# A change to a kernel

A Trainium2 kernel in raw Bass. Each change is traced through the code before it is run; then its result is given, and at the end why.

## The inputs

From the reference program:

~~~python
D_MODEL = 1024
BATCH = 1
SEQ = 1024
DEPTH = 1
DEC_BATCH = 1
DEC_SEQ = 64
PAST_LEN = 128
CHUNK = 64
HEAD_DIM = 64
MIX_WIDTH = D_MODEL
W_A = MIX_WIDTH // 2
W_B = MIX_WIDTH - W_A
H_A = W_A // HEAD_DIM
H_B = W_B // HEAD_DIM
N_PREV_CHUNKS = 8
BAND_CHUNKS = N_PREV_CHUNKS + 1
BAND_PAST = N_PREV_CHUNKS * CHUNK
REL_CLIP = 128
N_REL = 2 * REL_CLIP + 1
Q_BLOCK = 128
N_GROUPS = 4
EXPERTS_PER_GROUP = 8
N_EXPERTS = N_GROUPS * EXPERTS_PER_GROUP
TOP_K_IN_GROUP = 2
D_EXPERT = D_MODEL // 4
IN_COLS = 3 * W_A + H_A + 3 * W_B
SPLITS = (W_A, 2 * W_A, 3 * W_A, 3 * W_A + H_A, 3 * W_A + H_A + W_B, 3 * W_A + H_A + 2 * W_B)
N_MOD = 6
RMS_EPS = 1e-6
ATTN_SCALE = HEAD_DIM ** -0.5
FORGET_BIAS_INIT = 3.0
kernel_name = 'hymba_fox_chunkband_hmoe_stream_step'
~~~

## The kernel

This version passes the check below. Parts that the changes do not touch are left out, as marked.

~~~python
from contextlib import ExitStack
import concourse.bass as bass
from concourse import mybir
F32 = mybir.dt.float32
F32R = mybir.dt.float32r
I32 = mybir.dt.int32
ALU = mybir.AluOpType
ACT = mybir.ActivationFunctionType
AX = mybir.AxisListType
P = 128
D = 1024
NC = D // P
SEQ, DEC, PAST = 1024, 64, 128
NT = SEQ // P
TOK = SEQ + DEC
HD = 64
PAIRS = 4
UNITS = 2 * (NT + 1)
KEYS = SEQ + PAST + DEC
BAND_TILES = 5
BAND = BAND_TILES * P
NG, EPG, NE = 4, 8, 32
NR = NG + NE
DE = 256
# ... lines 25 to 38 stand in the diff
SCALE = HD ** -0.5
EPS = 1e-6
NEG = -1e30 / SCALE
FAR = 1 << 20
BIG = 1e38
V_C, V_BADA, V_NMIX, V_ONORM, V_NFFN, V_END = 0, 16, 64, 72, 80, 88
K_ID, K_ONES = 0, P
K_PRIG = 2 * P
K_PRIE = K_PRIG + NG
K_BASE = K_PRIE + NE
# ... lines 49 to 57 stand in the diff
SH1, SC1, G1, SH2, SC2, G2 = range(6)
HALVES = 12
GROUP = 32
# ... lines 61 to 67 left out
def rows_of(t):
    return DEC if isinstance(t, int) and t == NT else P
# ... lines 70 to 76 left out
def rep(ap, dim, n):
    a = ap.unsqueeze(dim)
    shape = list(a.shape)
    shape[dim] = n
    return a.to_broadcast(shape)
class Scope:
# ... lines 83 to 85 left out
    def sb(self, name, shape, dt=F32):
        return self.ctx.enter_context(self.nc.sbuf_tensor(f"{self.name}_{name}_sb", shape, dt))
    def ps(self, name, shape, dt=F32):
        return self.ctx.enter_context(self.nc.psum_tensor(f"{self.name}_{name}_ps", shape, dt))
    def sem(self, name):
        self.sems.append(self.ctx.enter_context(self.nc.semaphore(f"{self.name}_{name}_sem")))
        return self.sems[-1]
class Own:
    def __init__(self, eng, sem, base=0):
        self.eng, self.sem, self.base, self.n = eng, sem, base, 0
    def __call__(self, ins, wait=True):
        ins.then_inc(self.sem, 1)
        self.n += 1
        if wait:
            self.eng.wait_ge(self.sem, self.base + self.n)
def build(nc, a, o):
    with ExitStack() as ctx:
        keep = Scope(nc, ctx, "keep")
        consts = keep.sb("consts", [P, K_END])
# ... lines 105 to 110 left out
        k = dict(
            waited=waited,
            consts=consts, vecs=vecs, mod=mod, rows_all=rows_all,
            w_out_ld=keep.sem("w_out_ld"), gates_ld=keep.sem("gates_ld"),
            forget=nc.dram_tensor("forget_bias", (8, KEYS), F32, kind="Internal").ap(),
            h2=nc.dram_tensor("h2_rows", (TOK, D), F32, kind="Internal").ap(),
            lists=nc.dram_tensor("lists", (LISTS, 4), I32, kind="Internal").ap(),
# ... lines 118 to 122 left out
        def place(name, at, shape, dt=F32):
# ... lines 124 to 146 left out
                attention(nc, Scope(nc, c, "att"), a, o, k, hT, w_split)
        with ExitStack() as c:
# ... lines 149 to 157 stand in the diff
                return nc.alloc_sbuf_tensor_at(name, shape, dt, offset=late + FLOAT * at)
            k["a_gu"] = place_late("a_gu", 0, [P, SLOTS, NC, 2 * DE])
            k["b_gu"][0] = place_late("b_gu0", SLOTS * GU, [P, NC, 2 * DE])
            k["first_rows"] = place_late("first_rows", 0, [P, SLOTS * GU // D, D])
            k["mix_oT"] = [[place_late(f"mix_oT_{n}{j}", GU + (2 * m + j) * D, [P, NC, P], F32R) for j in range(2)]
# ... lines 163 to 173 left out
def modulation_rows(pe, w, sc, out):
    parts = P // GROUP
    for kc in range(NC):
        first = GROUP * (kc % parts)
        ins = pe.matmul(out[first:first + GROUP, :], sc[:, kc, :], w[:, kc, :], start=(kc < parts), stop=(kc >= NC - parts))
    return ins
def modulate_in(nc, s, a, o, k, hT, w_split):
    consts, vecs, mod, wide = k["consts"], k["vecs"], k["mod"], k["wide"]
    h_hi, h_lo = hT
    TILES = NT + 1
# ... lines 184 to 222 left out
    def _(sp):
# ... lines 224 to 229 left out
        sp.dma_start(consts[:, :], a["consts"][:, 0:K_END]).then_inc(c_ld, 16)
# ... lines 231 to 247 left out
        entries = k["lists"].rearrange("(p n) c -> p (n c)", p=P)
        sp.dma_start(entries[:, 0:D], far).then_inc(k["far_stored"], 16)
        sp.dma_start(entries[:, D:LISTS // P * 4], far[:, 0:LISTS // P * 4 - D]).then_inc(k["far_stored"], 16)
# ... lines 251 to 397 left out
        own = Own(dve, own_dve)
# ... lines 399 to 462 left out
    first = n % PAIRS * P + (512 if banded(n) else 0)
# ... lines 464 to 467 left out
    first = max(0, t - BAND_TILES + 1) if band else 0
# ... lines 469 to 472 left out
TILES = NT + 1
# ... lines 474 to 479 left out
def attention(nc, s, a, o, k, hT, w_parts):
    consts, rows_all, vecs, mod = k["consts"], k["rows_all"], k["vecs"], k["mod"]
# ... lines 482 to 535 left out
        s.sem(n) for n in ("gates_stored", "wo_ld", "wo_upper", "wo_split", "wo_stored"))
    o_ready, oT_out, back_ready, rden_done, o_out = (
        s.sem(n) for n in ("o_ready", "oT_out", "back_ready", "rden_done", "o_out"))
# ... lines 539 to 541 left out
        blocks = len(keys[n][at])
# ... lines 543 to 550 left out
        first = SEQ - prompt.shape[0]
        begin, end = max(lo, first), min(hi, SEQ)
        cols = slice(n % PAIRS * P, n % PAIRS * P + P)
# ... lines 554 to 563 left out
        for at in range(TILES):
# ... lines 565 to 579 left out
        return at, rows_of(at), kb, sum(b[1] for b in kb), TILES * n + at
# ... lines 581 to 596 left out
        def group(n):
            return "b" if banded(n) else "a"
# ... lines 599 to 672 left out
        for sem in k["past"]:
# ... lines 674 to 767 left out
        own = Own(pool, norm_own)
# ... lines 769 to 955 left out
        last = None
# ... lines 957 to 1104 left out
    def _(act):
# ... lines 1106 to 1125 left out
        def exp(n, at, h):
            t, r, kb, wide, u = tile(n, at)
            act.wait_ge(max_done, 2 * u + h + 1)
            act.activation(probs[h][0:r, 0:wide], probs[h][0:r, 0:wide], ACT.Exp,
                           bias=nmax[0:r, 2 * at + h:2 * at + h + 1], scale=-1.0,
                           accum_out=denom[0:r, 2 * at + h:2 * at + h + 1]).then_inc(exp_done, 1)
        def columns_out(n, at):
            t, r, _, _, u = tile(n, at)
            act.wait_ge(o_ready, u + 1)
            act.activation(oT[:, 0:r], o_ps[:, 0:r], ACT.Copy).then_inc(oT_out, 1)
# ... lines 1136 to 1148 left out
        def head_squares(n, at):
            t, r, _, _, u = tile(n, at)
# ... lines 1151 to 1157 left out
            first = pair_columns(n).start
            for h in range(2):
                ins = act.activation(squares[0:r, h, :], rows_all[0:r, t, first + HD * h:first + HD * h + HD], ACT.Square,
                                     accum_out=head_ms[0:r, n % 2, 2 * at + h:2 * at + h + 1])
            ins.then_inc(head_sums, 1)
        own = Own(act, own_act)
        def magnitudes():
            own(act.activation(e_rows[0], z, ACT.Abs), wait=False)
            own(act.activation(e_rows[1], z_end, ACT.Abs))
        def log_terms():
            own(act.activation(e_rows[0], e_rows[0], ACT.Exp, scale=-1.0), wait=False)
# ... lines 1169 to 1171 left out
        def late_out(n):
            act.wait_ge(k["mrow_ready"], n + 1)
            act.wait_ge(k["mod_ready"], n - 1)
            act.activation(mod_rows[n % 2], late_row_ps[n % 2], ACT.Copy).then_inc(k["mrow_out"], 1)
# ... lines 1176 to 1185 left out
        last = None
        for n in range(ALL):
            for at in range(TILES):
# ... lines 1189 to 1201 left out
                last = n, at
        rows_out(*last)
        head_squares(*last)
def mix_out(nc, s, a, o, k):
    consts, rows_all, route = k["consts"], k["rows_all"], k["route"]
    waited = k["waited"]
    ident = consts[:, K_ID:K_ID + P]
    ones = consts[:, K_ONES:K_ONES + P]
    w_hi, w_lo = k["w_out_home"]
    g1, sh2, a2 = k["gate_home"]
    w_r = s.sb("w_r", [P, NC, NR])
    b_r = s.sb("b_r", [P, NR])
    earlier = s.sb("earlier", [P, P])
    half = s.sb("minus_half", [P, 1])
    oT_hi, oT_lo = k["mix_oT"]
    y, h2, x = k["mix_rows"]
    h2T = k["mix_h2T"]
    ms, rstd = s.sb("ms", [P, 1]), s.sb("rstd", [P, 1])
    lg = s.sb("lg", [P, 2, NR])
    gmax = s.sb("gmax", [P, 2])
    dg, eg, pri_g, pen = (s.sb(n, [P, 2, NG]) for n in ("dg", "eg", "pri_g", "pen"))
    gsum, best_g, best_e = (s.sb(n, [P, 2]) for n in ("gsum", "best_g", "best_e"))
    em, em2, pri_e, picked = (s.sb(n, [P, 2, NE]) for n in ("em", "em2", "pri_e", "picked"))
    top = s.sb("top", [P, 2, 8])
    oh = s.sb("oh", [P, 2, 2, NE])
    dv, ev, den = (s.sb(n, [P, 2]) for n in ("dv", "ev", "den"))
    before = s.sb("before", [P, NE])
    slot = s.sb("slot", [P, 2, NE])
# ... lines 1230 to 1240 stand in the diff
    lg_ps, pos_ps = s.ps("lg", [P, 2, 256]), s.ps("pos", [P, 512])
    ld, zeroed, half_set, x_ld = s.sem("ld"), s.sem("zeroed"), s.sem("half_set"), s.sem("x_ld")
    oT_ready, oT_upper, oT_out = s.sem("oT_ready"), s.sem("oT_upper"), s.sem("oT_out")
    y_ready, y_used = s.sem("y_ready"), s.sem("y_used")
    x1_done, xsq_done, ms_done, rstd_done = (s.sem(n) for n in ("x1_done", "xsq_done", "ms_done", "rstd_done"))
    scaled_h2, h2_ready = s.sem("scaled_h2"), s.sem("h2_ready")
# ... lines 1247 to 1262 stand in the diff
    def _(sp):
        def load_x(t):
# ... lines 1265 to 1268 left out
        load_x(0)
        sp.dma_start(w_r[:, :, :], a["w_r"]).then_inc(ld, 16)
# ... lines 1271 to 1276 stand in the diff
            r = rows_of(t)
            if t + 1 < TILES:
                load_x(t + 1)
            else:
# ... lines 1281 to 1286 stand in the diff
    @block.gpsimd
    def _(pool):
        pool.memset(half[:, :], -0.5).then_inc(half_set, 1)
        pool.memset(entry[:, :, :, :], 0).then_inc(zeroed, 1)
        pool.memset(before[:, :], 0.0).then_inc(zeroed, 1)
# ... lines 1292 to 1303 stand in the diff
                pool.wait_ge(x_ld, 16 * (t + 1))
# ... lines 1305 to 1307 left out
            pool.tensor_tensor(rstd[0:r, :], ms[0:r, :], half[0:r, :], ALU.pow).then_inc(rstd_done, 1)
# ... lines 1309 to 1319 stand in the diff
            r = rows_of(t)
            if t:
                pe.wait_ge(oT_out, t)
            for c in range(NC):
                ins = pe.transpose(oT_ps[:, c, 0:r], rows_all[0:r, t, c * P:(c + 1) * P], ident[0:r, 0:r])
            ins.then_inc(oT_ready, 1)
        def project(t, n):
            r, j = rows_of(t), t % 2
            cols = slice(512 * n, 512 * n + 512)
# ... lines 1329 to 1338 left out
        def transpose_h(t):
            r = rows_of(t)
            pe.wait_ge(h2_ready, t + 1)
            if t:
                pe.wait_ge(h2T_out, t)
            for c in range(NC):
# ... lines 1345 to 1374 stand in the diff
        pe.wait_ge(k["w_out_ld"], 32)
        for t in range(TILES):
# ... lines 1377 to 1384 left out
            if t >= 2:
                route(t - 2)
# ... lines 1387 to 1397 stand in the diff
            lane = slice(BLOCK * m, BLOCK * m + BLOCK)
            pe.matmul(h2T_ps[lane, 0, 0:LOOK], cols[:, m:m + 1].to_broadcast([P, BLOCK]), ident[:, 0:LOOK],
                      start=True, stop=True)
        for m in range(2):
            pe.matmul(y_ps[0:1, m * LOOK:(m + 1) * LOOK], cols[:, 2 + m:3 + m], ident[:, 0:LOOK], start=True, stop=True)
# ... lines 1403 to 1405 left out
    def _(act):
        def upper(t):
# ... lines 1408 to 1411 left out
            act.activation(oT_hi[j][:, :, 0:r], oT_ps[:, :, 0:r], ACT.Copy).then_inc(oT_upper, 1)
        def columns(t):
            r = rows_of(t)
            act.wait_ge(h2T_ready, t + 1)
            if t:
# ... lines 1417 to 1431 stand in the diff
            if t:
                act.wait_ge(rstd_done, t)
            act.activation(y[0:r, :], rows_all[0:r, t, :], ACT.Square, accum_out=ms[0:r, :]).then_inc(xsq_done, 1)
        upper(0)
# ... lines 1436 to 1447 stand in the diff
        own = Own(dve, own_dve)
        def lower(t):
            r, j = rows_of(t), t % 2
            dve.wait_ge(oT_upper, t + 1)
            dve.tensor_tensor(oT_lo[j][:, :, 0:r], oT_ps[:, :, 0:r], oT_hi[j][:, :, 0:r], ALU.subtract).then_inc(oT_out, 1)
# ... lines 1453 to 1463 left out
        def mean_square(t):
            r = rows_of(t)
            dve.wait_ge(xsq_done, t + 1)
            dve.tensor_scalar(ms[0:r, :], ms[0:r, :], 1.0 / D, EPS, ALU.mult, ALU.add).then_inc(ms_done, 1)
        def scale_h2(t):
            r = rows_of(t)
            dve.wait_ge(rstd_done, t + 1)
            if t:
                dve.wait_ge(h2_stored, 16 * t)
                dve.wait_ge(h2T_ready, t)
            dve.scalar_tensor_tensor(h2[0:r, :], rows_all[0:r, t, :], rstd[0:r, 0:1], a2[0:r, cond_of(t), :],
                                     ALU.mult, ALU.mult).then_inc(scaled_h2, 1)
            if late(t):
# ... lines 1477 to 1542 stand in the diff
        for t in range(TILES):
            if t + 1 < TILES:
# ... lines 1545 to 1581 stand in the diff
        own(dve.tensor_scalar(over[:, :], at[:, :], float(NE), -float(NE), ALU.is_ge, ALU.mult))
        own(dve.tensor_tensor(passed[:, :], place[:, :], passed[:, :], ALU.subtract), wait=False)
        own(dve.tensor_tensor(at[:, :], at[:, :], over[:, :], ALU.add))
        own(dve.scalar_tensor_tensor(passed[:, :], at[:, :], float(REGION // BLOCK), passed[:, :], ALU.mult, ALU.add))
        own(dve.tensor_scalar(cols[:, 0:2], passed[:, :], float(BLOCK), float(DUMMY), ALU.mult, ALU.min), wait=False)
        own(dve.tensor_scalar(cols[:, 2:4], at[:, :], float(NE - 1), None, ALU.min), wait=False)
        own(dve.tensor_scalar(half_i[:, :], steps[:, :], 1.0, None, ALU.add))
# ... lines 1589 to 1595 stand in the diff
    consts, waited, route = k["consts"], k["waited"], k["route"]
    table, nb, some, ended, done, steps, cols = (route[n] for n in ("table", "nb", "some", "ended", "done", "steps", "cols"))
    at, x, y = route["at"], k["x"], k["y"]
# ... lines 1599 to 1605 stand in the diff
    rank, first, held = (s.sb(n, [P, 2 * NE]) for n in ("rank", "first", "held"))
    ahead_i = s.sb("ahead_i", [P, 1], I32)
# ... lines 1608 to 1612 left out
    y_ps = s.ps("y", [P, D])
    TILES = NT + 1
    rows_all = k["rows_all"]
    ya, norm, g2 = k["first_rows"][:, 0:TILES, :], k["first_rows"][:, TILES, :], k["first_rows"][:, TILES + 1:TILES + 3, :]
# ... lines 1617 to 1629 stand in the diff
        s.sem(n) for n in ("gu_ready", "gate_done", "hidden_done", "hT_ready", "hT_out"))
# ... lines 1631 to 1634 left out
        s.sem(n) for n in ("summed", "gated", "x_done", "sq_done", "ms_done", "rstd_done", "out_ready"))
# ... lines 1636 to 1650 left out
    def following(eng, p, n, do):
        if p // 2 < SURE:
            do()
        elif p < STEPS:
            with eng.If(n > p // 2):
                do()
            with eng.Else():
                eng.nop()
    def weights(eng, ex, gu, dn, gu_sem, dn_sem):
        if gu is not None:
            eng.dma_start(gu, a["w_gu"][bass.ds(ex, 1)].rearrange("a p k n -> p (a k) n")).then_inc(gu_sem, 16)
        if dn is not None:
            eng.dma_start(dn, a["w_dn"][bass.ds(ex, 1)].rearrange("a p k n -> p (a k) n")).then_inc(dn_sem, 16)
    @block.sync
    def _(sp):
        def load(m):
# ... lines 1667 to 1669 left out
        def landed(m):
            sp.wait_ge(slot_ld[m % SLOTS], 32 * (m // SLOTS + 1))
            sp.sem_inc(loaded, 1)
        def where(m, body):
            with sp.If(loads > m):
                body(m)
            with sp.Else():
                sp.nop()
        def follow(m):
            last = look(sp, T_FREE, m - SLOTS, 1, STEPS)
            alone(sp, y_ready, last, waited)
            load(m)
# ... lines 1682 to 1690 stand in the diff
            if m + SLOTS < NE:
                where(m + SLOTS, follow)
        n = look(sp, T_ROUNDS, 0, 1, ROUNDS)
        alone(sp, gu_ready, 2 * n, waited)
        sp.dma_start(norm, rep(a["norm_final"], 0, P)).then_inc(norm_ld, 16)
# ... lines 1696 to 1699 left out
        alone(sp, scattered[0], 16 * n, waited)
        alone(sp, scattered[1], 16 * n, waited)
        for t in range(TILES):
            r = rows_of(t)
            sp.dma_start(ya[0:r, t, :], k["yrows"][t * P:t * P + r, :]).then_inc(back[t], 16)
            sp.dma_start(yb[0:r, t, :], k["yrows"][t * P + TOK:t * P + TOK + r, :]).then_inc(back[t], 16)
# ... lines 1706 to 1712 left out
    def _(pool):
        def listing(p):
            pool.indirect_dma_start(entry[:, p, :], None, k["lists"], bass.IndirectOffsetOnAxis(ap=at[:, p:p + 1], axis=0),
                                    bounds_check=LISTS - 1, oob_is_err=False).then_inc(listed[p % 4], 16)
        def gather(p):
# ... lines 1718 to 1729 stand in the diff
        pool.memset(half[:, :], -0.5).then_inc(half_set, 1)
# ... lines 1731 to 1737 left out
        def body(p, n):
# ... lines 1739 to 1741 left out
            pool.indirect_dma_start(k["yrows"], bass.IndirectOffsetOnAxis(ap=entry[:, p, 1:2], axis=0), y[p % 2][:, :], None,
                                    bounds_check=2 * TOK - 1, oob_is_err=False).then_inc(scattered[p % 2], 16)
# ... lines 1744 to 1746 left out
        for t in range(TILES):
            r = rows_of(t)
            pool.wait_ge(sq_done, t + 1)
            pool.tensor_scalar(ms[0:r, t:t + 1], ms[0:r, t:t + 1], 1.0 / D, EPS, ALU.mult, ALU.add).then_inc(ms_done, 1)
# ... lines 1751 to 1753 left out
    def _(pe):
        def transpose_x(p):
            pe.wait_ge(gathered[p % 3], 16 * (p // 3 + 1))
# ... lines 1757 to 1759 left out
        def gate_up(p):
            slot = look(pe, T_SLOT, p, 0, SLOTS - 1)
            need = look(pe, T_NEED, p, 1, NE)
            alone(pe, loaded, need, waited)
            pe.wait_ge(gu_ld[p % 3], 16 * (p // 3 + 1))
# ... lines 1765 to 1778 left out
        def down(p):
            slot = look(pe, T_SLOT, p, 0, SLOTS - 1)
            pe.wait_ge(dn_ld[p % 2], 16 * (p // 2 + 1))
# ... lines 1782 to 1834 left out
    def _(act):
        def expert(p):
            return look(act, T_EXPERT, p, 0, NE - 1)
        def load_gu(p, ex):
            weights(act, ex, b_gu[p % 3][:, :, :], None, gu_ld[p % 3], None)
        def load_dn(p, ex):
            weights(act, ex, None, b_dn[p % 2][:, :, :], None, dn_ld[p % 2])
        def move_xT(p):
            act.wait_ge(xT_ready, p + 1)
            act.activation(xT[:, 0:4, :], xT_ps[:, 0:4, :], ACT.Copy).then_inc(xT_out_act, 1)
        def silu(p):
            act.wait_ge(gu_ready, p + 1)
# ... lines 1847 to 1858 stand in the diff
            following(act, p + 3, n, lambda: load_gu(p + 3, expert(p + 3)))
            following(act, p + 2, n, lambda: move_xT(p + 2))
# ... lines 1861 to 1865 left out
            if p >= 2:
                act.wait_ge(scattered[p % 2], 16 * (p // 2))
# ... lines 1868 to 1871 left out
        for t in range(TILES):
# ... lines 1873 to 1875 left out
            act.activation(squares[0:r, :], ya[0:r, t, :], ACT.Square, accum_out=ms[0:r, t:t + 1]).then_inc(sq_done, 1)
# ... lines 1877 to 1890 stand in the diff
        own(dve.tensor_scalar(ahead_i[:, :], count[:, :], 86.0, None, ALU.mult))
        own(dve.tensor_scalar(ahead_i[:, :], ahead_i[:, :], 8, None, ALU.logical_shift_right))
        own(dve.tensor_copy(over[:, :], ahead_i[:, :]))
        own(dve.scalar_tensor_tensor(cols[:, 0:1], over[:, :], -float(SLOTS), count[:, :], ALU.mult, ALU.add))
        own(dve.tensor_scalar(held[:, :], rank[:, :], index, None, ALU.is_le))
# ... lines 1896 to 1902 left out
        dve.tensor_tensor(cols[:, 3:4], count[:, :], steps[:, :], ALU.min).then_inc(cols_done, 1)
        dve.wait_ge(table_ready, 1)
        dve.tensor_copy(table[:, T_SLOT:T_ROUNDS], y_ps[0:1, 0:4 * LOOK + 1]).then_inc(table_set, 1)
# ... lines 1906 to 1914 left out
        def body(p, n):
# ... lines 1916 to 1923 left out
            if p >= 2:
                dve.wait_ge(scattered[p % 2], 16 * (p // 2))
# ... lines 1926 to 1947 left out
def constants():
    import numpy as np
    c = np.zeros((P, K_ALL), np.float32)
    i, j = np.arange(P)[:, None], np.arange(P)[None, :]
    c[:, K_ID:K_ID + P] = i == j
    c[:, K_OWN:K_OWN + P] = np.where(j <= i, 0.0, NEG)
    c[:, K_BEFORE:K_BEFORE + P] = i < j
# ... lines 1955 to 1968 stand in the diff
    import concourse.bacc as bacc
    from concourse.bass_utils import run_bass_kernel_spmd
    x = {name: np.asarray(v) for name, v in inputs.items()}
# ... lines 1972 to 2023 left out
~~~

## The check

Each version is built for the chip and then run in the instruction-level simulator with its race detector on. The run must end, and the outputs must be finite and agree with the reference within bounds. A version can fail by a data race, a semaphore race, a deadlock, NaN or inf, wrong values, a read of memory that it has not written, or a refusal by the build. The simulator fills memory that was never written with NaN and refuses most reads of bytes that still belong to an earlier tile.

## Change 1, to the kernel above

~~~diff
--- before.py
+++ after.py
@@ -25,14 +25,15 @@
 BLOCK = 64
 NBLK = (2 * TOK + NE * (BLOCK - 1)) // BLOCK
 ROUNDS = (NBLK + 3) // 4
-REGION = TOK
+REGION = TOK + BLOCK
+ENTRIES = 2 * NE + 2
 DUMMY = NE * REGION
 LISTS = DUMMY + P
 SLOTS = 3
 STEPS = 2 * ROUNDS
 SURE = (2 * TOK // P + 1) // 2
 LOOK = STEPS
-A_FIRST, B_FIRST = 0, NE - 1
+A_FIRST, A_SECOND, B_FIRST, B_SECOND = 0, 1, NE - 1, NE - 2
 T_FIRST, T_EXPERT, T_SLOT, T_NEED, T_HELD, T_FREE = (LOOK * n for n in range(6))
 T_LOADS, T_ROUNDS = 6 * LOOK, 6 * LOOK + 1
 TABLE = 6 * LOOK + 2
@@ -49,9 +50,11 @@
 K_TOK = K_BASE + NE
 K_SUM = K_TOK + 4
 K_FOLD = K_SUM + 2
-K_SOME = K_FOLD + 1
+K_SOME = K_FOLD + LOOK
 K_ORDER = K_SOME + NE
-K_HEADS = K_ORDER + NE
+K_ROUND = K_ORDER + NE
+K_AT = K_ROUND + NE
+K_HEADS = K_AT + 1
 K_END = K_HEADS + 8
 K_OWN, K_BEFORE = K_END, K_END + P
 K_ALL = K_END + 2 * P
@@ -149,9 +152,11 @@
             route = Scope(nc, c, "route")
             k["route"] = dict(
                 table=route.sb("table", [1, TABLE], I32), at=route.sb("at", [P, LOOK], I32),
-                nb=route.sb("nb", [P, 2, NE]), some=route.sb("some", [P, 2 * NE]), ended=route.sb("ended", [P, 2 * NE]),
-                done=route.sb("done", [P, 2, 2 * NE]), steps=route.sb("steps", [P, 1]), cols=route.sb("cols", [P, 8]))
+                nb=route.sb("nb", [P, ENTRIES]), some=route.sb("some", [P, 2 * NE]), ended=route.sb("ended", [P, ENTRIES]),
+                done=route.sb("done", [P, 2, ENTRIES]), entries=route.sb("entries", [P, LOOK, 4], I32), steps=route.sb("steps", [P, 1]), cols=route.sb("cols", [P, 8]))
             k["first_ld"] = [route.sem(f"first_ld_{n}") for n in ("a", "b_gu", "b_dn")]
+            k["second_ld"] = [route.sem(f"second_ld_{n}") for n in ("a", "b_gu", "b_dn")]
+            k["first_listed"], k["first_gathered"] = route.sem("first_listed"), route.sem("first_gathered")
             late = nc.sbuf_base
             route.sb("late", [P, (SLOTS + 1) * GU])
             def place_late(name, at, shape, dt=F32):
@@ -1230,11 +1235,12 @@
     junk = s.sb("junk", [P, 2, NE])
     slot_f = s.sb("slot_f", [P, 2, 2])
     slot_i = s.sb("slot_i", [P, 2, 2], I32)
-    tok = s.sb("tok", [P, 2, 2, 2])
+    tok = s.sb("tok", [P, 2, 2])
+    first_at = s.sb("first_at", [P, 1], I32)
     entry = s.sb("entry", [P, 2, 2, 4], I32)
     table, nb, some, ended, done, steps, cols = (route[n] for n in ("table", "nb", "some", "ended", "done", "steps", "cols"))
     nb_i, half_i = s.sb("nb_i", [P, NE], I32), s.sb("half_i", [P, 1], I32)
-    beyond, spare = s.sb("beyond", [P, 1]), s.sb("spare", [P, 2, 2 * NE])
+    beyond, spare = s.sb("beyond", [P, 1]), s.sb("spare", [P, 2, ENTRIES])
     place, at, passed, over = (s.sb(n, [P, 2]) for n in ("place", "at", "passed", "over"))
     oT_ps, h2T_ps = s.ps("oT", [P, NC, P]), s.ps("h2T", [P, NC, P])
     y_ps = s.ps("y", [P, D])
@@ -1247,16 +1253,16 @@
     h2_stored = s.sem("h2_stored")
     h2T_ready, h2T_out, lg_ready, lg_used = s.sem("h2T_ready"), s.sem("h2T_out"), s.sem("lg_ready"), s.sem("lg_used")
     dg_done, eg_done, dv_done, ev_done = s.sem("dg_done"), s.sem("eg_done"), s.sem("dv_done"), s.sem("ev_done")
-    picked_done, pos_ready, slots_done, listed = (s.sem(n) for n in ("picked_done", "pos_ready", "slots_done", "listed"))
+    picked_done, pos_ready, slots_done = (s.sem(n) for n in ("picked_done", "pos_ready", "slots_done"))
+    listed = [s.sem(f"listed{j}") for j in range(2)]
     cols_done, table_ready = s.sem("cols_done"), s.sem("table_ready")
+    x_zeroed, first_at_set = s.sem("x_zeroed"), s.sem("first_at_set")
     own_dve, g_own = s.sem("own_dve"), s.sem("g_own")
     xp, xs = a["x_prompt"][0], a["x_sample"][0]
     block = s.ctx.enter_context(nc.Block())
-    GROUPS = [(t,) for t in range(NT - 1)] + [(NT - 1, NT)]
-    def ends(t):
-        return t is not None and t >= 0 and any(g[-1] == t for g in GROUPS)
-    def group(t):
-        return next((n, g) for n, g in enumerate(GROUPS) if t in g)
+    last_pos_ps = oT_ps[:, 0, 0:2 * NE]
+    def positions_of(t):
+        return last_pos_ps[:, 0:NE] if t == NT else pos_ps[:, 0:NE]
     def late(t):
         return t == NT
     @block.sync
@@ -1271,6 +1277,7 @@
         sp.dma_start(b_r[:, :], rep(a["b_r"], 0, P)).then_inc(ld, 16)
         sp.dma_start(earlier[:, :], a["consts"][:, K_BEFORE:K_BEFORE + P]).then_inc(ld, 16)
         a_ld, b_gu_ld, b_dn_ld = k["first_ld"]
+        a2_ld, b2_gu_ld, b2_dn_ld = k["second_ld"]
         sp.dma_start(k["a_gu"][:, 0, :, :], a["w_gu"][A_FIRST]).then_inc(a_ld, 16)
         sp.dma_start(k["b_gu"][0][:, :, :], a["w_gu"][B_FIRST]).then_inc(b_gu_ld, 16)
         for t in range(TILES):
@@ -1281,6 +1288,10 @@
                 sp.wait_ge(y_ready, TILES)
                 sp.dma_start(k["a_dn"][:, 0, :, :], a["w_dn"][A_FIRST]).then_inc(a_ld, 16)
                 sp.dma_start(k["b_dn"][0][:, :, :], a["w_dn"][B_FIRST]).then_inc(b_dn_ld, 16)
+                sp.dma_start(k["b_gu"][1][:, :, :], a["w_gu"][B_SECOND]).then_inc(b2_gu_ld, 16)
+                sp.dma_start(k["b_dn"][1][:, :, :], a["w_dn"][B_SECOND]).then_inc(b2_dn_ld, 16)
+                sp.dma_start(k["a_gu"][:, 1, :, :], a["w_gu"][A_SECOND]).then_inc(a2_ld, 16)
+                sp.dma_start(k["a_dn"][:, 1, :, :], a["w_dn"][A_SECOND]).then_inc(a2_ld, 16)
             sp.wait_ge(h2_ready, t + 1)
             sp.dma_start(k["h2"][t * P:t * P + r, :], h2[0:r, :]).then_inc(h2_stored, 16)
         sp.wait_ge(h2_stored, 16 * TILES)
@@ -1292,12 +1303,12 @@
         pool.memset(lg[:, :, :], 0.0).then_inc(zeroed, 1)
         pool.wait_ge(half_set, 1)
         def scatter(t):
-            r, j = rows_of(t), group(t)[1].index(t)
+            r, j = rows_of(t), t % 2
             alone(pool, slots_done, t + 1, waited)
             for pick in range(2):
                 pool.indirect_dma_start(k["lists"], bass.IndirectOffsetOnAxis(ap=slot_i[0:r, j, pick:pick + 1], axis=0),
                                         entry[0:r, j, pick, :], None, bounds_check=LISTS - 1, oob_is_err=False)\
-                    .then_inc(listed, 16)
+                    .then_inc(listed[j], 16)
         for t in range(TILES):
             r = rows_of(t)
             if not late(t):
@@ -1309,11 +1320,20 @@
             if not late(t):
                 pool.wait_ge(scaled_h2, t + 1)
                 pool.tensor_tensor(h2[0:r, :], h2[0:r, :], sh2[0:r, cond_of(t), :], ALU.add).then_inc(h2_ready, 1)
-            if ends(t - 2):
+            if t >= 2:
                 scatter(t - 2)
-        for t in GROUPS[-1]:
+        for t in (NT - 1, NT):
             scatter(t)
-        pool.wait_ge(listed, 32 * TILES)
+        for j in range(2):
+            pool.wait_ge(listed[j], 32 * ((TILES + 1 - j) // 2))
+        pool.wait_ge(first_at_set, 1)
+        pool.indirect_dma_start(route["entries"][:, 0, :], None, k["lists"], bass.IndirectOffsetOnAxis(ap=first_at[:, 0:1], axis=0),
+                                bounds_check=LISTS - 1, oob_is_err=False).then_inc(k["first_listed"], 16)
+        pool.wait_ge(k["first_listed"], 16)
+        pool.wait_ge(x_zeroed, 3)
+        pool.wait_ge(h2_stored, 16 * TILES)
+        pool.indirect_dma_start(k["x"][0][:, :], None, k["h2"], bass.IndirectOffsetOnAxis(ap=route["entries"][:, 0, 0:1], axis=0),
+                                bounds_check=TOK - 1, oob_is_err=False).then_inc(k["first_gathered"], 16)
     @block.tensor
     def _(pe):
         def transpose_o(t):
@@ -1345,30 +1365,24 @@
                 ins = pe.transpose(h2T_ps[:, c, 0:r], h2[0:r, c * P:(c + 1) * P], ident[0:r, 0:r])
             ins.then_inc(h2T_ready, 1)
         def route(t):
-            r, (_, g) = rows_of(t), group(t)
+            r = rows_of(t)
             pe.wait_ge(h2T_out, t + 1)
-            if g[0]:
-                pe.wait_ge(lg_used, g[0])
+            if t:
+                pe.wait_ge(lg_used, t)
             for c in range(NC):
-                ins = pe.matmul(lg_ps[0:r, g.index(t), 0:NR], h2T[:, c, 0:r], w_r[:, c, :], start=(c == 0), stop=(c == NC - 1))
+                ins = pe.matmul(lg_ps[0:r, 0, 0:NR], h2T[:, c, 0:r], w_r[:, c, :], start=(c == 0), stop=(c == NC - 1))
             ins.then_inc(lg_ready, 1)
         def positions(t):
-            n, g = group(t)
-            pe.wait_ge(picked_done, n + 1)
-            if g[0]:
-                pe.wait_ge(slots_done, g[0])
-            for j, u in enumerate(g):
-                r = rows_of(u)
-                out = pos_ps[0:r, NE * j:NE * j + NE]
-                pe.matmul(out, earlier[0:r, 0:r], picked[0:r, j, :], start=True, stop=False)
-                for i in range(j):
-                    pe.matmul(out, ones[:, 0:r], picked[:, i, :], start=False, stop=False)
-                ins = pe.matmul(out, ones[:, 0:r], before[:, :], start=False, stop=True)
-            if g[-1] == NT:
-                total = pos_ps[:, 2 * NE:3 * NE]
-                for j, u in enumerate(g):
-                    r = rows_of(u)
-                    pe.matmul(total, ones[0:r, :], picked[0:r, j, :], start=(j == 0), stop=False)
+            r, own_picks = rows_of(t), picked[0:rows_of(t), t % 2, :]
+            pe.wait_ge(picked_done, t + 1)
+            if t and t != NT:
+                pe.wait_ge(slots_done, t)
+            out = positions_of(t)[0:r, :]
+            pe.matmul(out, earlier[0:r, 0:r], own_picks, start=True, stop=False)
+            ins = pe.matmul(out, ones[:, 0:r], before[:, :], start=False, stop=True)
+            if t == NT:
+                total = last_pos_ps[:, NE:2 * NE]
+                pe.matmul(total, ones[0:r, :], own_picks, start=True, stop=False)
                 ins = pe.matmul(total, ones, before[:, :], start=False, stop=True)
             ins.then_inc(pos_ready, 1)
         transpose_o(0)
@@ -1387,11 +1401,12 @@
             project(t, 1)
             if t:
                 transpose_h(t - 1)
-            if ends(t - 2):
+            if t >= 2:
                 positions(t - 2)
         route(NT - 1)
         transpose_h(NT)
         route(NT)
+        positions(NT - 1)
         positions(NT)
         pe.wait_ge(cols_done, 1)
         for m in range(2):
@@ -1417,15 +1432,16 @@
                 act.wait_ge(lg_ready, t)
             act.activation(h2T[:, :, 0:r], h2T_ps[:, :, 0:r], ACT.Copy).then_inc(h2T_out, 1)
         def exps(t):
-            n, g = group(t)
-            act.wait_ge(dg_done, n + 1)
-            r = rows_of(g[0])
-            for j in range(len(g)):
-                ins = act.activation(eg[0:r, j, :], dg[0:r, j, :], ACT.Exp, accum_out=gsum[0:r, j:j + 1])
-            ins.then_inc(eg_done, 1)
-            act.wait_ge(dv_done, n + 1)
-            ins = act.activation(ev[0:r, 0:len(g)], dv[0:r, 0:len(g)], ACT.Exp)
-            ins.then_inc(ev_done, 1)
+            r, j = rows_of(t), t % 2
+            act.wait_ge(dg_done, t + 1)
+            act.activation(eg[0:r, j, :], dg[0:r, j, :], ACT.Exp, accum_out=gsum[0:r, j:j + 1]).then_inc(eg_done, 1)
+            act.wait_ge(dv_done, t + 1)
+            act.activation(ev[0:r, j:j + 1], dv[0:r, j:j + 1], ACT.Exp).then_inc(ev_done, 1)
+        def clear_x():
+            act.wait_ge(h2_ready, TILES)
+            for j in range(3):
+                act.activation(k["x"][j][:, :].rearrange("p (m n) -> p m n", n=P), rep(ones, 1, D // P), ACT.Copy, scale=0.0)\
+                   .then_inc(x_zeroed, 1)
         def square(t):
             r = rows_of(t)
             act.wait_ge(x1_done, t + 1)
@@ -1436,12 +1452,14 @@
         for t in range(TILES):
             if t + 1 < TILES:
                 upper(t + 1)
-            if ends(t - 2):
+            if t >= 2:
                 exps(t - 2)
             if t:
                 columns(t - 1)
             square(t)
         columns(NT)
+        clear_x()
+        exps(NT - 1)
         exps(NT)
     @block.vector
     def _(dve):
@@ -1477,66 +1495,59 @@
                 dve.wait_ge(scaled_h2, t + 1)
                 dve.tensor_tensor(h2[0:r, :], h2[0:r, :], sh2[0:r, cond_of(t), :], ALU.add).then_inc(h2_ready, 1)
         def choose(t):
-            n, g = group(t)
-            r, w = rows_of(g[0]), len(g)
+            r, j = rows_of(t), t % 2
             dve.wait_ge(lg_ready, t + 1)
-            for j, u in enumerate(g):
-                v = rows_of(u)
-                dve.tensor_tensor(lg[0:v, j, :], lg_ps[0:v, j, 0:NR], b_r[0:v, :], ALU.add).then_inc(lg_used, 1)
+            dve.tensor_tensor(lg[0:r, j, :], lg_ps[0:r, 0, 0:NR], b_r[0:r, :], ALU.add).then_inc(lg_used, 1)
             dve.wait_ge(lg_used, t + 1)
-            groups, best, gains = lg[0:r, 0:w, 0:NG], pri_g[0:r, 0:w, :], dg[0:r, 0:w, :]
-            own(dve.tensor_reduce(gmax[0:r, 0:w], groups, AX.X, ALU.max))
-            dve.tensor_tensor(gains, groups, rep(gmax[0:r, 0:w], 2, NG), ALU.subtract).then_inc(dg_done, 1)
-            dve.wait_ge(dg_done, n + 1)
-            own(dve.scalar_tensor_tensor(best, gains, 0.0, rep(consts[0:r, K_PRIG:K_PRIG + NG], 1, w), ALU.is_equal, ALU.mult))
-            own(dve.tensor_reduce(best_g[0:r, 0:w], best, AX.X, ALU.max))
-            own(dve.tensor_tensor(pen[0:r, 0:w, :], best, rep(best_g[0:r, 0:w], 2, NG), ALU.is_equal))
-            own(dve.tensor_scalar(pen[0:r, 0:w, :], pen[0:r, 0:w, :], 2e30, -1e30, ALU.mult, ALU.add))
-            own(dve.tensor_tensor(em[0:r, 0:w, :].rearrange("p t (g e) -> p t g e", g=NG),
-                                  lg[0:r, 0:w, NG:NR].rearrange("p t (g e) -> p t g e", g=NG),
-                                  rep(pen[0:r, 0:w, :], 3, EPG), ALU.min), wait=False)
+            groups, best, gains = lg[0:r, j, 0:NG], pri_g[0:r, j, :], dg[0:r, j, :]
+            own(dve.tensor_reduce(gmax[0:r, j:j + 1], groups, AX.X, ALU.max))
+            dve.tensor_tensor(gains, groups, gmax[0:r, j:j + 1].to_broadcast([r, NG]), ALU.subtract).then_inc(dg_done, 1)
+            dve.wait_ge(dg_done, t + 1)
+            own(dve.scalar_tensor_tensor(best, gains, 0.0, consts[0:r, K_PRIG:K_PRIG + NG], ALU.is_equal, ALU.mult))
+            own(dve.tensor_reduce(best_g[0:r, j:j + 1], best, AX.X, ALU.max))
+            own(dve.tensor_tensor(pen[0:r, j, :], best, best_g[0:r, j:j + 1].to_broadcast([r, NG]), ALU.is_equal))
+            own(dve.tensor_scalar(pen[0:r, j, :], pen[0:r, j, :], 2e30, -1e30, ALU.mult, ALU.add))
+            own(dve.tensor_tensor(em[0:r, j, :].rearrange("p (g e) -> p g e", g=NG),
+                                  lg[0:r, j, NG:NR].rearrange("p (g e) -> p g e", g=NG),
+                                  rep(pen[0:r, j, :], 2, EPG), ALU.min), wait=False)
             alone(dve, own_dve, own.n, waited)
-            for j in range(w):
-                own(dve.max(top[0:r, j, :], em[0:r, j, :]), wait=(j == w - 1))
-            dve.tensor_tensor(dv[0:r, 0:w], top[0:r, 0:w, 1], top[0:r, 0:w, 0], ALU.subtract).then_inc(dv_done, 1)
-            src, pri = em[0:r, 0:w, :], pri_e[0:r, 0:w, :]
+            own(dve.max(top[0:r, j, :], em[0:r, j, :]))
+            dve.tensor_tensor(dv[0:r, j:j + 1], top[0:r, j, 1:2], top[0:r, j, 0:1], ALU.subtract).then_inc(dv_done, 1)
+            src, pri = em[0:r, j, :], pri_e[0:r, j, :]
             for m in range(2):
-                own(dve.tensor_tensor(pri, src, rep(top[0:r, 0:w, m], 2, NE), ALU.is_equal))
-                own(dve.tensor_tensor(pri, pri, rep(consts[0:r, K_PRIE:K_PRIE + NE], 1, w), ALU.mult))
-                own(dve.tensor_reduce(best_e[0:r, 0:w], pri, AX.X, ALU.max))
-                own(dve.tensor_tensor(oh[0:r, m, 0:w, :], pri, rep(best_e[0:r, 0:w], 2, NE), ALU.is_equal))
+                own(dve.tensor_tensor(pri, src, top[0:r, j, m:m + 1].to_broadcast([r, NE]), ALU.is_equal))
+                own(dve.tensor_tensor(pri, pri, consts[0:r, K_PRIE:K_PRIE + NE], ALU.mult))
+                own(dve.tensor_reduce(best_e[0:r, j:j + 1], pri, AX.X, ALU.max))
+                own(dve.tensor_tensor(oh[0:r, m, j, :], pri, best_e[0:r, j:j + 1].to_broadcast([r, NE]), ALU.is_equal))
                 if m == 0:
-                    own(dve.scalar_tensor_tensor(em2[0:r, 0:w, :], oh[0:r, 0, 0:w, :], -3e38, em[0:r, 0:w, :],
-                                                 ALU.mult, ALU.add))
-                    src = em2[0:r, 0:w, :]
-            dve.tensor_tensor(picked[0:r, 0:w, :], oh[0:r, 0, 0:w, :], oh[0:r, 1, 0:w, :], ALU.add).then_inc(picked_done, 1)
+                    own(dve.scalar_tensor_tensor(em2[0:r, j, :], oh[0:r, 0, j, :], -3e38, em[0:r, j, :], ALU.mult, ALU.add))
+                    src = em2[0:r, j, :]
+            if t:
+                dve.wait_ge(pos_ready, t)
+                own(dve.tensor_tensor(before[:, :], before[:, :], picked[:, 1 - j, :], ALU.add), wait=False)
+            dve.tensor_tensor(picked[0:r, j, :], oh[0:r, 0, j, :], oh[0:r, 1, j, :], ALU.add).then_inc(picked_done, 1)
         def enter(t):
-            n, g = group(t)
-            r, w = rows_of(g[0]), len(g)
-            if g[0]:
-                dve.wait_ge(listed, 32 * g[0])
-            dve.wait_ge(eg_done, n + 1)
-            dve.wait_ge(ev_done, n + 1)
-            weight = entry[0:r, 0:w, :, 2].bitcast(F32)
-            own(dve.scalar_tensor_tensor(den[0:r, 0:w], ev[0:r, 0:w], 1.0, gsum[0:r, 0:w], ALU.add, ALU.mult))
-            own(dve.reciprocal(weight[:, :, 0], den[0:r, 0:w]))
-            dve.tensor_tensor(weight[:, :, 1], weight[:, :, 0], ev[0:r, 0:w], ALU.mult)
-            own(dve.tensor_copy(entry[0:r, 0:w, :, 0:2], tok[0:r, 0:w, :, :]))
+            r, j = rows_of(t), t % 2
+            if t >= 2:
+                dve.wait_ge(listed[j], 32 * (t // 2))
+            dve.wait_ge(eg_done, t + 1)
+            dve.wait_ge(ev_done, t + 1)
+            weight = entry[0:r, j, :, 2].bitcast(F32)
+            own(dve.scalar_tensor_tensor(den[0:r, j:j + 1], ev[0:r, j:j + 1], 1.0, gsum[0:r, j:j + 1], ALU.add, ALU.mult))
+            own(dve.reciprocal(weight[:, 0:1], den[0:r, j:j + 1]))
+            dve.tensor_tensor(weight[:, 1:2], weight[:, 0:1], ev[0:r, j:j + 1], ALU.mult)
+            own(dve.tensor_copy(entry[0:r, j, :, 0:2], tok[0:r, :, :]))
             if t != NT:
-                own(dve.tensor_scalar(tok[:, :, :, :], tok[:, :, :, :], float(P), None, ALU.add), wait=False)
-            dve.wait_ge(pos_ready, n + 1)
-            for j, u in enumerate(g):
-                v = rows_of(u)
-                own(dve.tensor_tensor(slot[0:v, j, :], pos_ps[0:v, NE * j:NE * j + NE], consts[0:v, K_BASE:K_BASE + NE], ALU.add))
-                for m in range(2):
-                    own(dve.tensor_tensor_reduce(junk[0:v, m, :], slot[0:v, j, :], oh[0:v, m, j, :], 1.0, 0.0, ALU.mult, ALU.add,
-                                                 slot_f[0:v, j, m:m + 1]), wait=(m == 1))
-                if t != NT:
-                    own(dve.tensor_tensor(before[:, :], before[:, :], picked[:, j, :], ALU.add))
-                dve.tensor_copy(slot_i[0:v, j, :], slot_f[0:v, j, :]).then_inc(slots_done, 1)
-        for j in range(2):
-            own(dve.tensor_scalar(tok[:, j, :, :], consts[:, K_TOK:K_TOK + 4].rearrange("p (a b) -> p a b", a=2),
-                                  float(P * j), None, ALU.add))
+                own(dve.tensor_scalar(tok[:, :, :], tok[:, :, :], float(P), None, ALU.add), wait=False)
+            dve.wait_ge(pos_ready, t + 1)
+            own(dve.tensor_tensor(slot[0:r, j, :], positions_of(t)[0:r, :], consts[0:r, K_BASE:K_BASE + NE], ALU.add))
+            for m in range(2):
+                own(dve.tensor_tensor_reduce(junk[0:r, m, :], slot[0:r, j, :], oh[0:r, m, j, :], 1.0, 0.0, ALU.mult, ALU.add,
+                                             slot_f[0:r, j, m:m + 1]), wait=(m == 1))
+            dve.tensor_copy(slot_i[0:r, j, :], slot_f[0:r, j, :]).then_inc(slots_done, 1)
+        own(dve.tensor_copy(tok[:, :, :], consts[:, K_TOK:K_TOK + 4].rearrange("p (a b) -> p a b", a=2)))
+        dve.tensor_copy(first_at[:, :], consts[:, K_AT:K_AT + 1]).then_inc(first_at_set, 1)
+        own(dve.tensor_copy(nb[:, 2 * NE:ENTRIES], ones[:, 0:ENTRIES - 2 * NE]))
         lower(0)
         dve.wait_ge(zeroed, 3)
         dve.wait_ge(k["gates_ld"], 96)
@@ -1545,37 +1556,40 @@
                 lower(t + 1)
             if t == 2:
                 dve.wait_ge(ld, 48)
-            if ends(t - 2):
+            if t >= 2:
                 choose(t - 2)
             gated(t)
-            if ends(t - 2):
+            if t >= 2:
                 enter(t - 2)
             mean_square(t)
             scale_h2(t)
+        choose(NT - 1)
         choose(NT)
+        enter(NT - 1)
         enter(NT)
         index = consts[:, K_TOK:K_TOK + 1]
         own = Own(dve, g_own)
-        cnt = pos_ps[:, 2 * NE:3 * NE]
-        one = ones[:, 0:2 * NE]
-        own(dve.tensor_tensor(nb[:, 0, :], cnt, consts[:, K_SOME:K_SOME + NE], ALU.max))
-        own(dve.tensor_scalar(nb_i[:, :], nb[:, 0, :], float(BLOCK - 1), None, ALU.add))
+        cnt = last_pos_ps[:, NE:2 * NE]
+        one = ones[:, 0:ENTRIES]
+        several, single = nb[:, 0:NE], nb[:, NE:2 * NE]
+        own(dve.tensor_tensor(several, cnt, consts[:, K_SOME:K_SOME + NE], ALU.max))
+        own(dve.tensor_tensor(nb_i[:, :], several, consts[:, K_ROUND:K_ROUND + NE], ALU.add))
         own(dve.tensor_scalar(nb_i[:, :], nb_i[:, :], 6, None, ALU.logical_shift_right))
-        own(dve.tensor_copy(nb[:, 1, :], nb_i[:, :]))
-        own(dve.tensor_tensor(nb[:, 0, :], nb[:, 1, :], consts[:, K_ORDER:K_ORDER + NE], ALU.add))
-        own(dve.scalar_tensor_tensor(nb[:, 0, :], nb[:, 0, :], 1.0, nb[:, 1, :], ALU.is_gt, ALU.mult))
-        own(dve.tensor_tensor(nb[:, 1, :], nb[:, 1, :], nb[:, 0, :], ALU.subtract))
-        blocks = nb[:, :, :].rearrange("p a n -> p (a n)")
+        own(dve.tensor_copy(single, nb_i[:, :]))
+        own(dve.tensor_tensor(several, single, consts[:, K_ORDER:K_ORDER + NE], ALU.add))
+        own(dve.scalar_tensor_tensor(several, several, 1.0, single, ALU.is_gt, ALU.mult))
+        own(dve.tensor_tensor(single, single, several, ALU.subtract))
+        blocks, total = nb[:, :], ended[:, ENTRIES - 1:ENTRIES]
         own(dve.tensor_tensor_scan(ended[:, :], one, blocks, 0.0, ALU.mult, ALU.add))
-        own(dve.tensor_scalar(half_i[:, :], ended[:, 2 * NE - 1:2 * NE], 1.0, None, ALU.add))
+        own(dve.tensor_scalar(half_i[:, :], total, 1.0, None, ALU.add))
         own(dve.tensor_scalar(half_i[:, :], half_i[:, :], 1, None, ALU.logical_shift_right))
         own(dve.tensor_copy(steps[:, :], half_i[:, :]))
         own(dve.tensor_scalar(beyond[:, :], index, steps[:, 0:1], float(P), ALU.is_ge, ALU.mult))
-        own(dve.tensor_scalar(at[:, 0:1], index, -1.0, ended[:, 2 * NE - 1:2 * NE], ALU.mult, ALU.add))
+        own(dve.tensor_scalar(at[:, 0:1], index, -1.0, total, ALU.mult, ALU.add))
         own(dve.tensor_tensor(place[:, 0:1], index, beyond[:, :], ALU.add), wait=False)
         own(dve.tensor_scalar(over[:, 0:1], at[:, 0:1], steps[:, 0:1], 2.0 * P, ALU.is_le, ALU.mult))
         own(dve.scalar_tensor_tensor(place[:, 1:2], at[:, 0:1], -1.0, over[:, 0:1], ALU.add, ALU.add))
-        own(dve.tensor_tensor(done[:, :, :], rep(ended[:, :], 1, 2), rep(place[:, :], 2, 2 * NE), ALU.is_le))
+        own(dve.tensor_tensor(done[:, :, :], rep(ended[:, :], 1, 2), rep(place[:, :], 2, ENTRIES), ALU.is_le))
         own(dve.tensor_tensor(spare[:, :, :], done[:, :, :], rep(blocks, 1, 2), ALU.mult), wait=False)
         own(dve.tensor_reduce(at[:, :], done[:, :, :], AX.X, ALU.add))
         own(dve.tensor_reduce(passed[:, :], spare[:, :, :], AX.X, ALU.add), wait=False)
@@ -1589,7 +1603,7 @@
         own(dve.tensor_scalar(half_i[:, :], half_i[:, :], 1, None, ALU.logical_shift_right))
         dve.tensor_copy(cols[:, 4:5], half_i[:, :]).then_inc(cols_done, 1)
         dve.wait_ge(table_ready, 1)
-        own(dve.tensor_scalar(route["at"][:, :], h2T_ps[:, 0, 0:LOOK], consts[:, K_FOLD:K_FOLD + 1], None, ALU.add), wait=False)
+        own(dve.tensor_tensor(route["at"][:, :], h2T_ps[:, 0, 0:LOOK], consts[:, K_FOLD:K_FOLD + LOOK], ALU.add), wait=False)
         own(dve.tensor_copy(table[:, 0:T_SLOT], y_ps[0:1, 0:T_SLOT]), wait=False)
         own(dve.tensor_copy(table[:, T_ROUNDS:TABLE], y_ps[0:1, T_ROUNDS:TABLE]))
 def experts(nc, s, a, o, k):
@@ -1599,7 +1613,7 @@
     ident = consts[:, K_ID:K_ID + P]
     index = consts[:, K_TOK:K_TOK + 1]
     a_gu, a_dn, b_gu, b_dn = k["a_gu"], k["a_dn"], k["b_gu"], k["b_dn"]
-    entry = s.sb("entries", [P, LOOK, 4], I32)
+    entry = route["entries"]
     xT = s.sb("xT", [P, NC, P])
     gate = s.sb("gate", [P, DE])
     hT = s.sb("hT", [P, 2, P])
@@ -1617,13 +1631,13 @@
     yb, squares = k["second"][:, 0:TILES, :], k["second"][:, TILES, :]
     ms, rstd, half = s.sb("ms", [P, TILES]), s.sb("rstd", [P, TILES]), s.sb("minus_half", [P, 1])
     sum_ps = [xT_ps[:, :, :].rearrange("p c n -> p (c n)"), gu_all_ps[:, :, :].rearrange("p c n -> p (c n)"), y_ps[:, :]]
-    listed = [s.sem(f"listed{j}") for j in range(4)]
-    gathered, scattered = [s.sem(f"gathered{j}") for j in range(3)], [s.sem(f"scattered{j}") for j in range(2)]
+    listed = [k["first_listed"]] + [s.sem(f"listed{j}") for j in range(1, 4)]
+    gathered, scattered = [k["first_gathered"]] + [s.sem(f"gathered{j}") for j in (1, 2)], [s.sem(f"scattered{j}") for j in range(2)]
     first_a, first_b_gu, first_b_dn = k["first_ld"]
-    gu_ld = [first_b_gu] + [s.sem(f"gu_ld{j}") for j in (1, 2)]
-    dn_ld = [first_b_dn, s.sem("dn_ld1")]
-    slot_ld = [first_a] + [s.sem(f"slot_ld{n}") for n in range(1, SLOTS)]
-    x_zeroed = s.sem("x_zeroed")
+    second_a, second_b_gu, second_b_dn = k["second_ld"]
+    gu_ld = [first_b_gu, second_b_gu, s.sem("gu_ld2")]
+    dn_ld = [first_b_dn, second_b_dn]
+    slot_ld = [first_a, second_a] + [s.sem(f"slot_ld{n}") for n in range(2, SLOTS)]
     own_dve, cols_done, table_ready, table_set = s.sem("own_dve"), s.sem("cols_done"), s.sem("table_ready"), s.sem("table_set")
     loaded, xT_ready, xT_out_act, xT_out_dve = (s.sem(n) for n in ("loaded", "xT_ready", "xT_out_act", "xT_out_dve"))
     gu_ready, gate_done, hidden_done, hT_ready, hT_out = (
@@ -1682,9 +1696,7 @@
         sp.wait_ge(table_set, 1)
         loads = look(sp, T_LOADS, 0, 1, NE)
         landed(0)
-        sp.wait_ge(gu_ld[1], 16)
-        where(1, load)
-        sp.wait_ge(dn_ld[1], 16)
+        sp.wait_ge(gu_ld[2], 16)
         where(2, load)
         for m in range(NE - 1):
             where(m + 1, landed)
@@ -1718,12 +1730,9 @@
             pool.wait_ge(listed[p % 4], 16 * (p // 4 + 1))
             pool.indirect_dma_start(x[p % 3][:, :], None, k["h2"], bass.IndirectOffsetOnAxis(ap=entry[:, p, 0:1], axis=0),
                                     bounds_check=TOK - 1, oob_is_err=False).then_inc(gathered[p % 3], 16)
-        for p in range(3):
+        for p in (1, 2):
             listing(p)
-        for j in range(3):
-            pool.memset(x[j][:, :], 0.0).then_inc(x_zeroed, 1)
-        pool.wait_ge(x_zeroed, 3)
-        for p in range(3):
+        for p in (1, 2):
             gather(p)
         for p in range(3, 6):
             listing(p)
@@ -1847,12 +1856,11 @@
             if p:
                 act.wait_ge(hT_ready, p)
             act.activation(gate[:, :], gu_ps[p % 2][:, 0:DE], ACT.Silu).then_inc(gate_done, 1)
-        held = {p: expert(p) for p in (1, 2)}
-        load_gu(1, held[1])
-        load_dn(1, held[1])
+        held = expert(2)
+        act.wait_ge(gathered[0], 16)
+        load_gu(2, held)
         move_xT(0)
         n = look(act, T_ROUNDS, 0, 1, ROUNDS)
-        following(act, 2, n, lambda: load_gu(2, held[2]))
         silu(0)
         move_xT(1)
         def body(p, n):
@@ -1877,14 +1885,14 @@
     @block.vector
     def _(dve):
         own = Own(dve, own_dve)
-        blocks = nb[:, :, :].rearrange("p a n -> p (a n)")
+        blocks = nb[:, 0:2 * NE]
         one = consts[:, K_ONES:K_ONES + 2 * NE]
         own(dve.tensor_scalar(some[:, :], blocks, 0.0, None, ALU.is_gt))
-        own(dve.tensor_tensor(first[:, :], ended[:, :], blocks, ALU.subtract), wait=False)
+        own(dve.tensor_tensor(first[:, :], ended[:, 0:2 * NE], blocks, ALU.subtract), wait=False)
         own(dve.tensor_tensor_scan(rank[:, :], one, some[:, :], 0.0, ALU.mult, ALU.add))
         own(dve.scalar_tensor_tensor(first[:, :], first[:, :], steps[:, 0:1], some[:, :], ALU.is_lt, ALU.mult))
         own(dve.tensor_reduce(cols[:, 4:5], first[:, :], AX.X, ALU.add), wait=False)
-        own(dve.tensor_tensor(held[:, :], done[:, 0, :], some[:, :], ALU.mult))
+        own(dve.tensor_tensor(held[:, :], done[:, 0, 0:2 * NE], some[:, :], ALU.mult))
         own(dve.tensor_reduce(count[:, :], held[:, :], AX.X, ALU.add))
         own(dve.scalar_tensor_tensor(cols[:, 1:2], count[:, :], 1.0, cols[:, 4:5], ALU.add, ALU.min))
         own(dve.tensor_scalar(count[:, :], cols[:, 1:2], -1.0, None, ALU.add))
@@ -1955,14 +1963,18 @@
     c[:, K_ONES:K_ONES + P] = 1.0
     c[:, K_PRIG:K_PRIG + NG] = NG - np.arange(NG)
     c[:, K_PRIE:K_PRIE + NE] = NE - np.arange(NE)
-    c[:, K_BASE:K_BASE + NE] = REGION * np.arange(NE)
+    last = np.arange(NE) >= B_SECOND
+    c[:, K_BASE:K_BASE + NE] = REGION * np.arange(NE) - BLOCK * last
     c[:, K_TOK:K_TOK + 4] = np.arange(P)[:, None] + np.array([0, 0, 0, TOK])
     c[:, K_SUM:K_SUM + 2] = i % GROUP == np.arange(2)
-    c[:, K_FOLD:K_FOLD + 1] = i % BLOCK
+    c[:, K_FOLD:K_FOLD + LOOK] = i % BLOCK
+    c[BLOCK:P, K_FOLD + 1] += REGION * B_SECOND - BLOCK - DUMMY
+    c[:, K_AT:K_AT + 1] = i % BLOCK + (i >= BLOCK) * (REGION * B_FIRST - BLOCK)
     c[:, K_HEADS:K_HEADS + 8] = i % 8 == np.arange(8)
-    ends = np.isin(np.arange(NE), (A_FIRST, B_FIRST))
-    c[:, K_SOME:K_SOME + NE] = ends
-    c[:, K_ORDER:K_ORDER + NE] = np.where(np.arange(NE) == A_FIRST, NBLK, np.where(np.arange(NE) == B_FIRST, -NBLK, 0))
+    ends = np.isin(np.arange(NE), (A_FIRST, A_SECOND))
+    c[:, K_SOME:K_SOME + NE] = ends | last
+    c[:, K_ORDER:K_ORDER + NE] = np.where(ends, NBLK, 0)
+    c[:, K_ROUND:K_ROUND + NE] = np.where(last, -1, BLOCK - 1)
     return c
 def kernel(**inputs):
     import numpy as np
~~~

### Trace

1. Inventory, in diff order.
- Constants: REGION 1088 to 1152, ENTRIES = 66, A_SECOND = 1, B_SECOND = 30. K_FOLD widens to LOOK columns; K_ROUND and K_AT are new.
- Route scope: nb becomes flat, and nb, ended and done now span 66 entries; `entries` moves here; `second_ld`, `first_listed` and `first_gathered` are new semaphores.
- mix_out buffers: tok shrinks, first_at is new, `listed` becomes two semaphores, and last_pos_ps lies in bank 0 of oT_ps.
- SP: four more weight loads after `y_ready`.
- Pool: scatter per tile, then listing 0 and gather 0.
- PE, ACT, DVE: per-tile routing with parity j; `before` is updated in choose; ACT clears x.
- Tail: block counts over 66 entries, and a two-dimensional fold.
- experts: preloads for p = 0 and 1; first loads, memsets and their waits removed.
- constants(): bases, folds, rounding.

2. Sizes. NBLK = (2176 + 2016)//64 = 65, ROUNDS = 17, STEPS = LOOK = 34, SURE = 9. Four experts now have at least one block. With all four empty the bound is (2176 + 28·63 + 4·64)/64 = 65.56, still 65. LISTS = 32·1152 + 128 = 36992, and /128·4 = 1156 columns. The far fill writes 1024 and then 132, so it covers the list.

3. Do list regions collide? Expert 29 can fill 29·1152 + 1088. Expert 30 starts at 30·1152 − 64, the same number, so they touch without overlap. Expert 31 starts at 31·1152 − 64; expert 30 ends 64 entries lower. Expert 31 ends below DUMMY. All addresses are exact in fp32.

4. Is the first block of experts 30 and 31 counted once? K_ROUND = −1 gives (max(cnt,1) − 1)>>6, one fewer than the rounded-up count. The two ones at nb[64:66] add it back. B index 0 has place = total − 1, so 65 entries are done and at becomes 33; 33·18·64 is clamped to DUMMY. B index 1 has place = total − 2, so 64 are done, at = 32, address DUMMY exactly. The fold adds `REGION * B_SECOND - BLOCK - DUMMY` in column 1 for partitions 64 and up, giving expert 30's first block. Column 0 is replaced by first_at: rows 0..63 address expert 0, rows 64..127 expert 31. Later blocks of 31 start at 31·1152, which is rank 64. The values agree. The expert table would say 31 for p = 1, but those weights are no longer fetched through it.

5. A side. Experts 0 and 1 get K_ORDER = NBLK and K_SOME = 1, so they come first and second among `several`. Slot 1 holding expert 1 is right. `slot_ld[1]` receives 16 + 16 = 32, what `landed(1)` expects. If `loads` were 1, slot 1's loads would never be waited for before first_rows is refilled; that needs expert 0 alone to cover at least 17 A-side steps, hence over 1000 of 1088 tokens. Ordinary inputs do not do this.

6. Beyond the end: an A index past steps gets +128, all 66 are done, at = 34, the remainder is nonnegative, and the address is clamped to DUMMY. For total = 65, steps = 33, B index 32 has at = 33, `is_le` masks it, and no block is processed twice.

7. `before` and `picked`. choose(0) skips the add. choose(1) waits pos_ready 1, adds picked[0], and writes picked[1]. choose(8) waits pos_ready 8, adds picked[1] of tile 7 over all 128 rows. Does the write to `before` race positions(t−1)? The pos_ready wait closes it. Does PE see the new `before`? The add has wait=False and PE waits only on picked_done. The later picked write carries that increment, and the Trainium skill states the VectorE queue is strict FIFO; the pipeline drain puts the next operation after the earlier one, and a semaphore fires on completion. The next add reads `before` after intervening own waits, which count the earlier increment. Rows 64..127 of picked[0] at tile 8 are stale, but own_picks stops at r = 64.

8. Tail order. PE: route(7), transpose_h(8), route(8), positions(7), positions(8). DVE: choose(7), choose(8), enter(7), enter(8). route(8) needs lg_used 8 from choose(7) and h2T_out 9 from columns(8), which needs lg_ready 8 from route(7). positions(7) needs slots_done 7, set by enter(6) in the loop. choose(8) needs pos_ready 8, available before enter(7). ACT runs columns(8), clear_x and exps(7); clear_x needs only h2_ready 9 from the loop. No cycle.

9. Parity buffers. choose(8) writes dg, dv and lg at j = 0; enter(6) already waited eg_done 7 and ev_done 7. The enter(7) buffers that have a parity index are all used at j = 1. tok and junk are shared only on DVE. Nothing is overwritten early.

10. PSUM. positions(8) writes bank 0 of oT_ps without slots_done, since pos_ps is still in use by enter(7). That bank's last readers are upper(8) and lower(8), ended by oT_out 9; the wait in project(8) is in left-out lines, but project(8) multiplies what they wrote. The `total` group starts after `out` has stopped: the bits clear and the data stays. DVE reads after pos_ready 9. For earlier tiles slots_done orders pos_ps, and lg_used orders lg_ps.

11. `listed`. enter(t) waits 32·(t//2): t = 2 gives 32, t = 8 gives 128 from scatters 0, 2, 4, 6. The same-parity scatter(t) comes only after slots_done from enter(t), so no mixed increments meet the wait. Final waits are 160 and 128, matching five and four tiles. slot_i and entry are rewritten after those waits.

12. Listing 0 and gather 0. first_at_set, listed, first_listed, x_zeroed 3 and h2_stored 144 precede their uses. first_at dies with the scope, but its DMA is finished. For the gather, entries and x persist, and PE waits gathered[0] 16. Listing 4 then reaches 32 on listed[0], gather 3 reaches 32 on gathered[0], both as expected. ACT Copy of ones at scale 0.0 gives zeros in all three x, replacing the removed memsets.

13. New preloads. a_gu slot 1 covers floats 4096..8191 of late, exactly mix_oT (GU plus four D). y_ready 9 follows the last projection if it counts once per tile; its increments are left out. The homes of b_gu[1], b_dn[1] and k["x"] are left out too. b_gu[1] and b_dn[1] take the same gate as a_dn[0]; x waits for h2_ready 9, after the gate vectors' last reads. Nothing printed shows an overlap. SBUF totals cannot be formed.

14. experts start. gu_ld[1] and dn_ld[1] get 16 each, matching p = 1. ACT loads only gu 2, and SP waits `gu_ld[2]` 16. The removed `following(act, 2)` was unconditional because 1 < SURE. Rank, first and held use the first 64 entries, which keep their meaning.

15. Operands. K_FOLD is now a tensor_tensor of one PSUM and one SBUF input, both [P,34], which is legal. The per-tile broadcasts match in shape.

16. Weighing. No fault follows from the printed lines. The riskiest new access is the early load of a_gu slot 1 and b_gu[1] into reused space, closed for the visible overlay by `sp.wait_ge(y_ready, TILES)`; the unseen homes keep some doubt. The forecast is a pass.

Verdict before the run: it passes the check (chance of passing: 82 in 100).

### Result

The version passed the check.

## Why change 1 passed

A near version failed with a semaphore race:

~~~text
SemaphoreRace: DVE (I-10217) waits for semaphore $234 mix_listed_sem >= 32, which can be met by Pool (I-8989) (incremented it to 16), Pool (I-8992) (incremented it to 32) and also by Pool (I-9004) (incremented it to 48), Pool (I-9007) (incremented it to 64): on hardware the wait may pass after either.
~~~

From that version to this one:

~~~diff
--- before.py
+++ after.py
@@ -1254,5 +1254,6 @@
     h2T_ready, h2T_out, lg_ready, lg_used = s.sem("h2T_ready"), s.sem("h2T_out"), s.sem("lg_ready"), s.sem("lg_used")
     dg_done, eg_done, dv_done, ev_done = s.sem("dg_done"), s.sem("eg_done"), s.sem("dv_done"), s.sem("ev_done")
-    picked_done, pos_ready, slots_done, listed = (s.sem(n) for n in ("picked_done", "pos_ready", "slots_done", "listed"))
+    picked_done, pos_ready, slots_done = (s.sem(n) for n in ("picked_done", "pos_ready", "slots_done"))
+    listed = [s.sem(f"listed{j}") for j in range(2)]
     cols_done, table_ready = s.sem("cols_done"), s.sem("table_ready")
     x_zeroed, first_at_set = s.sem("x_zeroed"), s.sem("first_at_set")
@@ -1308,5 +1309,5 @@
                 pool.indirect_dma_start(k["lists"], bass.IndirectOffsetOnAxis(ap=slot_i[0:r, j, pick:pick + 1], axis=0),
                                         entry[0:r, j, pick, :], None, bounds_check=LISTS - 1, oob_is_err=False)\
-                    .then_inc(listed, 16)
+                    .then_inc(listed[j], 16)
         for t in range(TILES):
             r = rows_of(t)
@@ -1324,5 +1325,6 @@
         for t in (NT - 1, NT):
             scatter(t)
-        pool.wait_ge(listed, 32 * TILES)
+        for j in range(2):
+            pool.wait_ge(listed[j], 32 * ((TILES + 1 - j) // 2))
         pool.wait_ge(first_at_set, 1)
         pool.indirect_dma_start(route["entries"][:, 0, :], None, k["lists"], bass.IndirectOffsetOnAxis(ap=first_at[:, 0:1], axis=0),
@@ -1528,5 +1530,5 @@
             r, j = rows_of(t), t % 2
             if t >= 2:
-                dve.wait_ge(listed, 32 * (t - 1))
+                dve.wait_ge(listed[j], 32 * (t // 2))
             dve.wait_ge(eg_done, t + 1)
             dve.wait_ge(ev_done, t + 1)
~~~

The easiest place to break is the wait in `enter(t)` that frees `entry` and `slot_i` of parity j. When it runs, scatters t-2 and t-1 may both be in flight; the waits in earlier `enter` calls covered the ones before them. In the near version every scatter incremented one `listed`, and `enter` waited for `32 * (t - 1)`. At t = 2 that is 32, meant for scatter 0. Scatter 1 needs `slots_done` 2, set by `enter(1)`, and nothing from `enter(2)` or from the completion of scatter 0, so its two DMAs could supply the count instead. The message shows this: >= 32 met by Pool increments to 16 and 32, and also by those to 48 and 64. The tile numbers are inferred (likely).

Here `.then_inc(listed[j], 16)` counts each parity alone, and `dve.wait_ge(listed[j], 32 * (t // 2))` asks for every increment issued so far: 32 at t = 2, 128 at t = 8. Scatter t of that parity needs `slots_done` t + 1, set after the wait.

The kernel before the change kept one semaphore, safe because `32 * g[0]` asked for all earlier scatters.

The rule comes from the message. The Trainium skill's DMA page agrees: DMAs in flight sharing a semaphore can fill each other's count, so each in-flight slot needs its own.

On a chip. No chip run of this version is shown, and a pass in the simulator leaves that open.

The trace in hindsight. The forecast was right, and step 11 decided it: "no mixed increments meet the wait". Its counts recompute: 32 at t = 2, 128 at t = 8, finals 160 and 128.

Step 5 is false in "needs expert 0 alone to cover at least 17 A-side steps". With expert 0 holding b blocks, its tokens' second picks fall in the same group and need at least b more, and experts 30 and 31 add two. The total is at least 2b + 2, so steps are at least b + 1. With b = 17, steps are at least 18, and `loads` cannot be 1.

Step 7 leans on "the pipeline drain", which the VectorE page says is no data-visibility fence; FIFO order and the increment of `picked_done` at completion of the later `picked` write carry it without the drain.

Steps 10 and 13 rested partly on left-out lines; the pass settles those doubts for the simulator only.

To carry over. When a wait on DMA completions is relaxed from all earlier transfers to only the older ones, check that every later transfer's increment of the same semaphore is ordered after the wait or after the increments that the wait counts; where it is ordered after neither, give buffers used in turn one semaphore each, or keep the wait for all earlier transfers.
